# A change to a kernel

A Trainium2 kernel in Tile. Each change is traced through the code before it is run; then its result is given, and at the end why.

## The inputs

From the reference program:

~~~python
D_MODEL = 1024
BATCH = 1
SEQ = 1024
DEPTH = 1
CHUNK = 64
N_META = 16
ATTN_HEADS = 8
ATTN_HEAD_DIM = 64
ATTN_WIDTH = ATTN_HEADS * ATTN_HEAD_DIM
Q_BLOCK = 128
SSM_WIDTH = 512
SSM_GROUP = 16
SSM_GROUPS = SSM_WIDTH // SSM_GROUP
SSM_STATE = 64
D_FF = 2816
CONV_WIDTH = 3
RMS_EPS = 1e-6
SPLITS = (ATTN_WIDTH, 2 * ATTN_WIDTH, 3 * ATTN_WIDTH, 3 * ATTN_WIDTH + ATTN_HEADS,
          3 * ATTN_WIDTH + ATTN_HEADS + SSM_WIDTH)
IN_WIDTH = 3 * ATTN_WIDTH + ATTN_HEADS + SSM_WIDTH + 2 * D_MODEL
kernel_name = "hybrid_fox_s5_convffn_meta"
_drawn_inputs = setup_inputs
def setup_inputs(seed: int = 0) -> dict:
    key = jax.random.key(seed)
    ks = jax.random.split(key, 24)
    f32 = jnp.float32
    n = lambda k, shape, s: jax.random.normal(k, shape, f32) * s
    L = DEPTH
    log_dt = jax.random.uniform(ks[13], (L, SSM_GROUPS), f32, math.log(1e-3), math.log(1e-1))
    lam_im = jnp.broadcast_to(math.pi * jnp.arange(SSM_STATE, dtype=f32), (L, SSM_GROUPS, SSM_STATE))
    return {
        "x": jax.random.normal(ks[0], (BATCH, SEQ, D_MODEL), f32),
        "meta_tokens": n(ks[1], (N_META, D_MODEL), 1.0),
        "norm_mix_g": 1.0 + n(ks[2], (L, D_MODEL), 0.02),
        "w_in": n(ks[3], (L, D_MODEL, IN_WIDTH), D_MODEL ** -0.5),
        "b_forget": 2.0 + n(ks[4], (L, ATTN_HEADS), 0.5),
        "w_attn_out": n(ks[5], (L, ATTN_WIDTH, D_MODEL), ATTN_WIDTH ** -0.5),
        "ssm_lambda_re": -0.5 + n(ks[6], (L, SSM_GROUPS, SSM_STATE), 0.01),
        "ssm_lambda_im": lam_im + n(ks[7], (L, SSM_GROUPS, SSM_STATE), 0.01),
        "ssm_b_re": n(ks[8], (L, SSM_GROUPS, SSM_STATE, SSM_GROUP), (2 * SSM_GROUP) ** -0.5),
        "ssm_b_im": n(ks[9], (L, SSM_GROUPS, SSM_STATE, SSM_GROUP), (2 * SSM_GROUP) ** -0.5),
        "ssm_c_re": n(ks[10], (L, SSM_GROUPS, SSM_GROUP, SSM_STATE), SSM_STATE ** -0.5),
        "ssm_c_im": n(ks[11], (L, SSM_GROUPS, SSM_GROUP, SSM_STATE), SSM_STATE ** -0.5),
        "ssm_d": n(ks[12], (L, SSM_WIDTH), 1.0),
        "ssm_log_dt": log_dt,
        "w_glu": n(ks[14], (L, SSM_WIDTH, 2 * D_MODEL), SSM_WIDTH ** -0.5),
        "w_o": n(ks[15], (L, D_MODEL, D_MODEL), D_MODEL ** -0.5),
        "norm_ffn_g": 1.0 + n(ks[16], (L, D_MODEL), 0.02),
        "w_ffn_up": n(ks[17], (L, D_MODEL, 2 * D_FF), D_MODEL ** -0.5),
        "ffn_conv_w": n(ks[18], (L, CONV_WIDTH, 2 * D_FF), CONV_WIDTH ** -0.5),
        "ffn_conv_b": n(ks[19], (L, 2 * D_FF), 0.01),
        "w_ffn_down": n(ks[20], (L, D_FF, D_MODEL), D_FF ** -0.5),
        "norm_final_g": 1.0 + n(ks[21], (D_MODEL,), 0.02),
    }
def setup_inputs(seed=0):
    import zlib
    import numpy as np
    out = dict(_drawn_inputs(seed))
    spreads = {}
    factors = {'norm_mix_g': 6.29,
     'ssm_lambda_re': 8.0,
     'ssm_lambda_im': 2.953,
     'ssm_b_re': 4.144,
     'ssm_b_im': 4.179,
     'ssm_c_re': 4.199,
     'ssm_c_im': 4.172,
     'ssm_log_dt': 3.037,
     'norm_ffn_g': 4.012,
     'ffn_conv_b': 8.0,
     'norm_final_g': 2.747}
    for name, (base, spread) in spreads.items():
        noise = np.random.default_rng([zlib.crc32(name.encode()), seed]).standard_normal(out[name].shape)
        drawn = base * np.exp(spread * noise) if base else spread * noise
        out[name] = __import__('jax').numpy.asarray(drawn.astype(out[name].dtype))
    for name, factor in factors.items():
        out[name] = (out[name] * factor).astype(out[name].dtype)
    return out
~~~

## The kernel

This version passes the check below. Parts that the changes do not touch are left out, as marked.

~~~python
import math
from contextlib import ExitStack
import concourse.bass as bass
import concourse.tile as tile
from concourse import mybir
from concourse.masks import make_identity
from concourse._compat import with_exitstack
F = mybir.dt.float32
R = mybir.dt.float32r
I32 = mybir.dt.int32
BF = mybir.dt.bfloat16
AF = mybir.ActivationFunctionType
# ... lines 13 to 16 left out
P = 128
D = 1024
KD = D // P
META = 16
SEQ = 1024
L = META + SEQ
H = 8
DH = 64
AW = H * DH
SW = 512
G = 32
GC = 16
# ... lines 29 to 33 left out
LQ = L - T0
CH = 8
NCH = L // CH
GQ = G // 4
# ... lines 38 to 41 left out
TILES = [(0, META)] + [(META + P * i, P) for i in range(SEQ // P)]
# ... lines 43 to 45 left out
    def tile(self, shape, dtype, tag, **k):
        return self.tags.get(tag, self.rest).tile(shape, dtype, tag=tag, **k)
@with_exitstack
def block_kernel(ctx, tc, x, meta, xbt, x0t, g1t, w_q, w_k, w_v, w_f, w_u, w_g, b_f, w_ao, lam_d, bw_d, cw_d,
# ... lines 50 to 53 left out
    V, S, GP, PE, SY = nc.vector, nc.scalar, nc.gpsimd, nc.tensor, nc.sync
    def pool(stack, name, bufs=1, side=None, **k):
# ... lines 56 to 67 left out
        return pp.tile([P, 512], F, tag="mm", name="mm", bufs=3)
    def po_ps():
        return pp.tile([P, 512], F, tag="po", name="po", bufs=1)
# ... lines 71 to 76 left out
    def t_ps(name="tp"):
        return pp.tile([P, 512], F, tag="tp", name=name, bufs=2)
    ident = cp.tile([P, P], F, name="ident")
    make_identity(nc, ident)
    nhalf = cp.tile([P, 1], F, name="nhalf")
    one = cp.tile([P, 1], F, name="one")
# ... lines 83 to 88 left out
    o_d = dp.tile([AW, L], F, name="o_d")
# ... lines 90 to 107 left out
    def split_lo(eng, out_, src, hi):
        return eng.tensor_tensor(out_, src, hi.bitcast(F), ALU.subtract)
    late, n_act = [], [0]
    def lo_by_dma(lo, hi, src):
        S.activation(lo, hi.bitcast(F), AF.Copy, scale=-1.0)
        GP.dma_start(lo, src.bitcast(R), accum_op=ALU.add)
# ... lines 114 to 142 left out
        for _ in gen:
            pass
    def norm_factor(pl, src, n, bufs=10, sq=None, behind=None):
# ... lines 146 to 158 left out
        V.scalar_tensor_tensor(out=xs[:n], in0=src, scalar=rs[:n], in1=gB[:n], op0=ALU.mult, op1=ALU.mult)
    def to_feature(xs, n, dhi, dlo, col, bank=st_ps):
        los = []
        for hf in range(2):
            tp = bank()
# ... lines 164 to 171 left out
        return pp.tile([P, 512], F, tag="mm", name="mm", bufs=3)
    def seven(pl, A, B, kh, pieces, shift, top, bot):
# ... lines 174 to 176 left out
        st = []
# ... lines 178 to 207 left out
        for q in st:
# ... lines 209 to 218 left out
    def token_forms(k, whole, f, T):
# ... lines 220 to 228 left out
        for f_, t_ in zip((f3, f2, f1, f4), (T[2], T[1], T[0], T[3])):
            S.copy(t_[0], f_)
            split_lo(V, t_[1], f_, t_[0])
    turn = [0]
    def rot():
        turn[0] += 1
        return (t_ps, s_ps, t_ps, s_ps, po_ps)[turn[0] % 5]()
    xp = pool(ctx, "feat", side="left")
    xhi = xp.tile([P, KD, L], R, name="xhi")
    xlo = xp.tile([P, KD, L], R, name="xlo")
# ... lines 239 to 245 left out
    uraw = [wp.tile([P, 2, SW], F, tag="raw", name="uraw") for _ in range(2)]
    uraw += [sp.tile([P, 2, SW], F, tag="Tm", name="uraw", bufs=2) for _ in range(2)]
    uh = [wp.tile([P, 2, SW], R, tag=tag, name="uh") for tag in ("whi", "wlo") for _ in range(2)]
    xm = sp.tile([META, D], F, tag="tq", name="xm", bufs=3)
    xT = {0: [sp.tile([P, 4, UN], F, tag="tq", name="xa", bufs=3) for _ in range(2)]}
    g1T = n1.tile([P, KD], F, name="g1T")
    ld = S.dma_start(g1T, g1t)
    after(S.activation(nhalf, one, AF.Copy, scale=-0.5), ld)
    ssm_log, ssm_outs, ssm_loads, ssm_steps = ssm(tc, after, sp, sio, st_ps, ident, u_d, y_d, lam_d, bw_d, cw_d, d_sk, l_dt)
    queue = []
    def load(dst, src):
        queue.append(SY.dma_start(dst, src))
# ... lines 258 to 264 left out
    def load_block(b, tag):
        xT[b] = [sp.tile([P, 4, UBLK[b][1]], F, tag=tag, name="xT", bufs=2) for _ in range(2)]
# ... lines 267 to 270 left out
        tag, bufs = ("Gm", 2) if i in (5, 6) else ("sy", 3)
# ... lines 272 to 277 left out
    us2, ul2 = (sp.tile([P, 2, n, SW if n == 2 else NCH], dt, tag=tag, name=nm, bufs=1)
                for n, dt, tag, nm in ((CH, F, "pd", "usb"), (2, R, "pc", "ul")))
    ul = [sio.tile([P, 2, SW], R, tag="U", name="ul", bufs=2) for _ in range(2)] + [ul2[:, i] for i in range(2)]
    st_u = ExitStack()
    up = pool(st_u, "uproj", side="left")
    us = [up.tile([P, CH, NCH], F, tag="usb", name="usb", bufs=2) for _ in range(2)]
    us += [us2[:, i] for i in range(2)]
    def part(ps, m, k, t, n):
# ... lines 286 to 291 left out
    head = []
# ... lines 293 to 299 left out
    def factors(b):
        tp = t_ps()
        t0, n_ = UBLK[b]
        for i in TB[b]:
            t, n = TILES[i]
            rs = norm_factor(n1, place[i][:n], n, behind=head[0])
            rb = rbs[:n, i % 3]
            V.tensor_copy(rb, rs[:n].broadcast_to([n, P]))
            PE.transpose(tp[:, t - t0:t - t0 + n], rb, ident[:n, :n])
        S.copy(spread[b], tp[:, :n_])
# ... lines 310 to 321 left out
    def u_product(b, m):
        ps = mm_ps()
        for k in range(KD):
            part(ps, m, k, *UBLK[b])
# ... lines 326 to 329 left out
    first = [mm_ps() for _ in range(4)]
    for k0, n in FIRST:
        j, sl = k0 // 2, slice(k0 % 2, k0 % 2 + n)
        for k in range(k0, k0 + n):
            features(0, k)
        cp_ = S.copy(uh[j][:, sl], uraw[j][:, sl])
        split_lo(V, ul[j][:, sl], uraw[j][:, sl], uh[j][:, sl])
        for m in range(4):
            for k in range(k0, k0 + n):
                part(first[m], m, k, 0, UN)
    head.append(cp_)
# ... lines 341 to 354 left out
    for b in (2, 3):
        last = normed_features(b)[1]
        if b == 2:
            gate0 = [(sio if tag == "sy" else sp).tile([P, KD, P], dt, tag=tag, name="g0", bufs=n)
                     for dt, tag, n in ((F, "Tm", 2), (R, "sy", 3), (R, "Tm", 2))]
# ... lines 360 to 362 left out
        else:
            late.append(last)
        if b == 3:
            for q in (0, 1):
                factors(q)
            for q in (0, 1):
                cp_, last = normed_features(q)
            late.append(cp_)
# ... lines 371 to 373 left out
    for m in range(4):
        ub = us[m][:, :, :rs01.shape[1] // CH]
        after(V.tensor_tensor(ub, ub, by_chunks(rs01), ALU.mult), last)
# ... lines 377 to 382 left out
    next(ssm_steps)
    after(ssm_log[n_log], ready)
    ssm_in, ssm_out, ssm_chain = next(ssm_steps)
    chains = {}
    def begin(q):
        ssm_in(q)
        chains[q] = ssm_chain(q)
        next(chains[q])
# ... lines 391 to 397 left out
    wf = fp.tile([P, KD, 64], R, name="wf")
# ... lines 399 to 403 left out
    split_lo(GP, wf[:, :, 32:32 + H], fraw, wf[:, :, :H])
# ... lines 405 to 407 left out
    okeep = {}
    def gate_chunk(i, pl, tanh):
# ... lines 410 to 425 left out
        if tanh:
            GP.tensor_scalar(gs, gs, 0.5, 0.5, ALU.mult, ALU.add)
            if pl is not gp_ and i == KD - 1:
                okeep["g"] = gs
# ... lines 430 to 437 left out
    def advance(q):
        while n_gate[0] < BEHIND[q]:
            next(gates)
# ... lines 441 to 443 left out
    def forget():
# ... lines 445 to 447 left out
        for t, n in BLK:
# ... lines 449 to 452 left out
            for r, a in ((0, 0), (32, HL)):
                lo, up_ = max(t, a), min(t + n, a + HL)
                if lo < up_:
                    sl, ri = slice(lo - a, up_ - a), slice(r, r + H)
# ... lines 457 to 460 left out
    def forget_steps(fl_, fx, ct, behind):
        after(V.scalar_tensor_tensor(out=fx, in0=fl_, scalar=-1.0, in1=fl_, op0=ALU.mult, op1=ALU.max), behind)
        for k_ in (dict(func=AF.Exp, scale=-1.0), dict(func=AF.Ln, bias=one[:FR])):
# ... lines 464 to 467 left out
        V.scalar_tensor_tensor(out=fx, in0=fl_, scalar=0.0, in1=fx, op0=ALU.min, op1=ALU.subtract)
        V.tensor_tensor_scan(fl_, one[:FR].broadcast_to([FR, HL]), fx, 0.0, ALU.mult, ALU.add)
# ... lines 470 to 477 left out
    after(ssm_log[n_log], last)
    begin(1)
    for q in range(4):
        next(chains[q])
# ... lines 482 to 487 left out
        if q == 1:
            next(ssm_steps)
# ... lines 490 to 496 left out
    def qk_tiles(pr):
        return {n: qps[pr % 2].tile([P, L], R, tag=n, name=n) for n in ("q0", "q1", "k0", "k1", "kl")}
    def project_qk(pr, t_, between=None):
        order = [None]
        for w in range(2):
            whi, wlo = wchunk((w_q, w_k)[w][pr], KD, GP, act=pr == 0)
            for t, n in BLK:
                ps = mm_ps()
                yield from dense_steps(ps[:, :n], whi, wlo, xhi[:, :, t:t + n], xlo[:, :, t:t + n], KD)
                s_ = slice(t, t + n)
                p0, p1 = ps[:64, :n], ps[64:, :n]
                if w == 0:
                    S.copy(t_["q0"][:64, s_], p0)
                    S.copy(t_["q1"][64:, s_], p1)
                    split_lo(V, t_["q0"][64:, s_], p0, t_["q0"][:64, s_])
                    split_lo(V, t_["q1"][:64, s_], p1, t_["q1"][64:, s_])
                else:
                    c0 = S.copy(t_["k0"][:64, s_], p0)
                    if order[0] is not None:
                        after(c0, order[0])
                    after(S.copy(t_["k1"][64:, s_], p1), c0)
                    after(S.copy(t_["k0"][64:, s_], p0), c0)
                    c0 = S.copy(t_["k1"][:64, s_], p1)
                    if between is not None and t + n < L:
                        next(between)
                        order[0] = between.send(c0)
                    split_lo(V, t_["kl"][:64, s_], p0, t_["k0"][:64, s_])
                    split_lo(V, t_["kl"][64:, s_], p1, t_["k1"][64:, s_])
        if between is not None:
            next(between)
# ... lines 527 to 531 left out
    zs = [[pl.tile([P, 2, L], R, name=f"z{w}{r}") for w in "hl"] for r, pl in enumerate((zqa, zqc))]
    T3, T2, T1 = ([zqb.tile([P, 2, TH], R, name=f"z{i}{w}") for w in "hl"] for i in (3, 2, 1))
# ... lines 534 to 538 left out
    def load_z():
        zts = []
        for m in range(4):
# ... lines 542 to 546 left out
            zts.append(zt)
        def split_z(m):
# ... lines 549 to 551 left out
            cut = split_lo(V, zl, zts[m][:, :, :w_], zh)
# ... lines 553 to 556 left out
        def part(r, h_, k):
            return zts[2 * r + k][:, :, NC2 * h_:NC2 * h_ + NC2]
        T4 = zblock(0, 1)
        for k in range(2):
            fa, fb = (gz["cg"].tile([P, L], F, tag="cg", name="zf", bufs=2) for _ in range(2))
            f1, f2, f3, f4 = (fold(f_[:, TH * q:TH * q + TH]) for f_ in (fa, fb) for q in range(2))
            after(V.tensor_tensor(f1, part(0, 1, k), part(0, 0, k), ALU.subtract), ssm_log[-1])
            after(GP.tensor_tensor(f3, part(1, 1, k), part(0, 1, k), ALU.subtract), ssm_outs[7])
            V.tensor_tensor(f2, part(1, 1, k), f1, ALU.subtract)
            V.tensor_tensor(f4, part(1, 0, k), f2, ALU.subtract)
            for f_, t_ in zip((fa, fa, fb, fb), (T1, T2, T3, T4)):
                q = 0 if t_ is T1 or t_ is T3 else TH
                hi, lo = t_[0][:, k], t_[1][:, k]
                after(S.copy(hi, f_[:, q:q + TH]), ssm_outs[6])
                split_lo(V, lo, f_[:, q:q + TH], hi)
            last_z = split_z(2 + k)
        return T4, last_z
    def glu(i):
# ... lines 575 to 579 left out
        def split_q(src):
# ... lines 581 to 583 left out
            split_lo(GP if n_used[0] % 7 in (5, 6) else V, t_[:, 1], src, t_[:, 0])
# ... lines 585 to 595 left out
    def gate(i, gs, ms, cg, behind=None):
        for q in range(3):
            sl = slice(342 * q, 342 * q + 342)
            sg = S.activation(cg[:, sl], cg[:, sl], AF.Sigmoid)
            if behind is not None:
                after(sg, behind)
            GP.tensor_tensor(cg[:, sl], cg[:, sl], gs[:, sl], ALU.mult)
            last = V.tensor_tensor(ms[:, sl], ms[:, sl], cg[:, sl], ALU.mult)
        SY.dma_start(m_d[P * i:P * i + P], ms)
        return last
# ... lines 606 to 610 left out
    for q in range(4):
        t_ = wp.tile([P, 2, 2, 2, P], R, tag="wlo" if q % 2 else "whi", name="ops")
        slots += [t_[:, 0], t_[:, 1]]
    t_ = zp.tile([P, 2, 2, 2, P], R, name="ops")
# ... lines 615 to 622 left out
    vt = vp.tile([P, len(TILES), H, P], R, name="vt")
    GP.memset(vt[:, 0].bitcast(F), 0.0)
    st_wv = ExitStack()
    wvp = pool(st_wv, "wv", side="left")
    wvh = wvp.tile([P, KD, AW], R, name="wvh")
    wvl = wvp.tile([P, KD, AW], R, name="wvl")
    def value_weights(q):
# ... lines 630 to 636 left out
        sl = slice(2 * q, 2 * q + 2)
        cp_ = S.copy(wvh[:, sl], raw)
        split_lo(V, wvl[:, sl], raw, wvh[:, sl])
        return cp_
    def values():
# ... lines 642 to 646 left out
        ahead = {c: lead(mm_ps(), *TILES[c]) for c in (1, 2)}
        for c, (t, n) in [*enumerate(TILES)][1:] + [(0, TILES[0])]:
            ps = ahead.get(c) or mm_ps()
            o = ps[:n]
            if c == 0:
                stacked(ps, vstk, wvh, wvl)
                mv = wvp.tile([32 + META, AW], F, name="mv")
# ... lines 654 to 656 left out
                p3 = mv.rearrange("p (h d) -> p h d", d=DH)
                for r in (0, 32):
                    S.copy(vt[r:r + n, c, :, :DH], p3[r:r + n])
                    split_lo(V, vt[r:r + n, c, :, DH:], p3[r:r + n], vt[r:r + n, c, :, :DH])
                continue
            else:
                if c not in ahead:
# ... lines 664 to 666 left out
            p3 = o.rearrange("p (h d) -> p h d", d=DH)
            S.copy(vt[:n, c, :, :DH], p3)
            split_lo(V, vt[:n, c, :, DH:], p3, vt[:n, c, :, :DH])
    firsts = [value_weights(q) for q in range(4)]
    gate(*last_glu, behind=firsts[3])
    vstk = stack(wvp, 0, META)
# ... lines 673 to 678 left out
    qps.append(pool(st_k, "qkB", side="left"))
    ap = pool(st_a, "attn", side="left")
    tm = ap.tile([P, META + 256], R, name="tm")
    GP.memset(tm.bitcast(F), 0.0)
    KS = [META + P * c for c in range(len(TILES))]
    qzero = [[ap.tile([P, P], R, name=f"qz{e}{j}") for j in range(2)] for e in range(2)]
# ... lines 685 to 687 left out
    pinned, shared = [None], []
    def pin(inst):
        if pinned[0] is not None:
            after(inst, pinned[0])
        pinned[0] = inst
        return inst
    def scores(t_, e, c, fb):
        t, n = TILES[c]
        kc = KS[c]
        Qs, Ks = t_[f"q{e}"], t_[f"k{e}"]
        hr = slice(64 * e, 64 * e + 64)
        m_ = max(n, 32)
        dg = kc - n
        qz = qzero[e][c % 2]
        GP.tensor_copy(qz[hr, :m_], Qs[hr, t:t + m_].bitcast(F))
        fm = ap.tile([P, P], F, tag="fm", name="fm", bufs=2)
        GP.affine_select(out=fm[:n, :n], in_=fb[:n, dg:kc], pattern=[[-1, n]],
                         compare_op=ALU.is_ge, fill=-1e30, base=0, channel_multiplier=1)
        pt = shared.pop() if c == 1 else ap.tile([P, L], F, tag="pt", name="pt", bufs=4)
        if c == 0:
            shared.append(pt)
            pt = pt[:, L - META:]
        mx = ap.tile([P, 6], F, tag="mx", name="mx", bufs=4)
        low = 3e38
        nb = -(-kc // 512)
        w = -(-kc // nb // 8) * 8
        ns = 0
        for b in range(nb):
            a0, a1 = b * w, min(kc, b * w + w)
            ps = s_ps()
            pin(PE.matmul(ps[:m_, :a1 - a0], Qs[:, t:t + m_], Ks[:, a0:a1], start=True, stop=False))
            pin(PE.matmul(ps[:m_, :a1 - a0], qz[:, :m_], t_["kl"][:, a0:a1], start=False, stop=True))
            for lo, hi, src in ((a0, min(a1, dg), fb), (max(a0, dg), a1, None)):
                if hi <= lo:
                    continue
                s_ = fb[:n, lo:hi] if src is not None else fm[:n, lo - dg:hi - dg]
                V.tensor_tensor_reduce(out=pt[:n, lo:hi], in0=ps[:n, lo - a0:hi - a0], in1=s_, scale=-0.125,
                                       scalar=low, op0=ALU.add, op1=ALU.min, accum_out=mx[:n, ns:ns + 1])
                low = mx[:n, ns:ns + 1]
                ns += 1
        nm = mx[:, 4:]
        S.activation(pt[:n, :kc], pt[:n, :kc], AF.Exp, bias=low, scale=-1.0, accum_out=nm[:n, 0:1])
# ... lines 730 to 793 stand in the diff
    GAN = len(QBLK) * 3 * KD
    stream = iter(())
    quota = [0.0, 0.0]
    marks = []
    def take(n):
        for _ in range(n):
            mm = next(stream, None)
            if mm is not None:
                pin(mm)
    def fill(part):
        quota[0] += quota[1] * part
        n = int(quota[0])
        quota[0] -= n
        take(n)
    def chain_(*gens):
        for g_ in gens:
            yield from g_
    def o_block(k, h_):
        return w_o[512 * k:512 * k + 512, 512 * h_:512 * h_ + 512]
    def out_weight_sums(i, first):
        steps = [[(3, o_block(0, 0), False), (1, o_block(0, 1), False)],
                 [(3, o_block(0, 1), True), (1, o_block(1, 1), True)],
                 [(2, to_d[3], False)], [(2, o_block(1, 1), True)], [(5, to_d[2], False)], [(5, o_block(1, 0), True)]]
        for p, src, more in steps[i] if i < len(steps) else ():
            d_ = GP.dma_start(to_d[p], src, accum_op=ALU.add) if more else SY.dma_start(to_d[p], src)
            after(d_, first)
    NP = H // 2
    shapes = [((0, 1, 2) if c == 1 else (c, c + 1), e) for c in range(1, len(TILES), 2) for e in range(2)]
    units = [(pr, cs, e) for pr in range(NP) for cs, e in shapes]
    mm_n[1] = False
    tiles_of, fbs, pts_of, obs = {0: qk}, {}, {}, {}
    last_pair = NP - 1
    def fill_of(pr):
        gens, cnt = [], 0
        if pr < last_pair:
            tiles_of[pr + 1] = qk_tiles(pr + 1)
            gens.append(project_qk(pr + 1, tiles_of[pr + 1]))
            cnt += QKN
        for i in range(sum(GA[:pr]), sum(GA[:pr + 1])):
            gens.append(gate_chunk(i, ap, True))
            cnt += GAN
        return chain_(*gens), cnt
    def spare_tiles():
        spare = qk_tiles(last_pair + 1)
        okeep[last_pair] = (spare["q0"], spare["q1"])
        okeep[0] = (spare["k0"], spare["k1"])
        of = spare["kl"].bitcast(F)
        SY.dma_start(of, o_d[:P])
        S.copy(spare["k0"], of)
        split_lo(GP, spare["k1"], of, spare["k0"])
    def scores_of(u, which):
        if u >= len(units):
            return
        pr, cs, e = units[u]
        if which == 0 and cs[0] == 0:
            if e == 0 and pr == last_pair:
                spare_tiles()
            fb = ap.tile([P, L], F, tag="fb", name="fb", bufs=2)
            SY.dma_start(fb, f_d[2 * pr + e].partition_broadcast(P))
            fbs[pr, e] = fb
        pts_of.setdefault(u, [])
        for c in (cs[:-1] if which == 0 else cs[-1:]):
            pts_of[u].append(scores(tiles_of[pr], e, c, fbs[pr, e]))
    stream, cnt = fill_of(0)
    take(24)
    cnt -= 24
# ... lines 860 to 892 stand in the diff
        SY.dma_start(dbg["o_d"], o_d)
    mm_n[1] = True
    st_o = ExitStack()
    mp = pool(st_o, "merged", side="right")
    merged = [mp.tile([P, LQ], F, tag=f"mr{i}", name=f"mr{i}") for i in range(KD)]
    st_m = ExitStack()
    mg = pool(st_m, "mergein", side="left")
    for m in (1, 2):
        of = merged[KD - m]
        S.dma_start(of, o_d[P * m:P * m + P, T0:])
        okeep[m] = mg.tile([P, LQ], R, name=f"ohi{m}"), mg.tile([P, LQ], R, name=f"olo{m}")
        S.copy(okeep[m][0], of)
        split_lo(V, okeep[m][1], of, okeep[m][0])
    added = []
    def side_loads(i):
        ga = None
        if i < KD - 1:
            ga = mg.tile([P, LQ], F, tag="ga", name="ga", bufs=2)
            SY.dma_start(ga, g_d[P * i:P * i + P])
        ld = SY.dma_start(merged[i], m_d[P * i:P * i + P])
        if i > 2:
            after(ld, added[i - 3])
        return ga
    def flat(t_):
        return t_.rearrange("p k n -> p (k n)")
    MINUS = (1, 2, 3, 6)
    JOINS = {4: 0, 5: 1, 6: 3}
    own_w = {0: (0, 0), 4: (1, 0), 6: (1, 1)}
    featq = [[flat(t_)[:, 2048 * q + 512 * w:2048 * q + 512 * w + 512] for w in range(4)]
             for t_ in (xhi, xlo) for q in range(4)]
    slots_of = {0: featq[:4], 4: featq[4:], 5: featq[:4], 2: featq[4:], 3: featq[:4]}
    wr = {}
    def out_weights(p, q, pl, tag, bufs=2):
        t_ = pl.tile([P, 2, 512], F, tag=tag, name="wr", bufs=bufs)
        src = (o_block(*own_w[p]) if p in own_w else to_d[p])[256 * q:256 * q + 256]
        ld = SY.dma_start(t_, src.rearrange("(c p) d -> p c d", p=P))
        if p == 4:
            after(ld, added[2 + 2 * q])
        for i in range(2):
            wr[p, 2 * q + i] = t_[:, i], src[P * i:P * i + P]
    def out_forms(p, j):
        a11, a21, a12, a22 = (merged[4 * k + j][:, 2 + 512 * h_:514 + 512 * h_] for k in range(2) for h_ in range(2))
        sub, add = ALU.subtract, ALU.add
# ... lines 936 to 946 left out
        split_lo(GP if p in (0, 4, 5) else V, slot[1], a_, slot[0])
        b_, src = wr.pop((p, j))
        S.copy(slot[2], b_)
        if p in (0, 4):
            split_lo(V, slot[3], b_, slot[2])
# ... lines 952 to 954 left out
    for mm in gate_chunk(KD - 1, mg, True):
        tc.add_manual_dep(mm.ins, marks[-1].ins.name, mybir.DependencyInfo(
            mybir.DependencyClass.NoSync, mybir.DependencyReason.DATA), reason="reserve")
    os_ = [(m, *(o[:, -LQ:] for o in okeep[m])) for m in (0, 3, 1, 2)]
    for i in range(KD):
        ga = ga0 if i == 0 else side_loads(i)
        ga = ga if i < KD - 1 else okeep["g"]
# ... lines 962 to 965 left out
        for t, n in QBLK:
            ps = mm_ps()
            for m, oh, ol in os_:
                PE.matmul(ps[:, :n], whi[:, m, :], oh[:, t:t + n], start=(m == 0), stop=False)
                PE.matmul(ps[:, :n], whi[:, m, :], ol[:, t:t + n], start=False, stop=False)
                PE.matmul(ps[:, :n], wlo[:, m, :], oh[:, t:t + n], start=False, stop=(m == 2))
            V.tensor_tensor(ga[:, t:t + n], ps[:, :n], ga[:, t:t + n], ALU.mult)
        added.append(V.tensor_tensor(mi, mi, ga, ALU.add))
# ... lines 974 to 979 left out
    u2t = [n2.tile([P, 2, 512], F, tag="xs", name="u2", bufs=2) for _ in range(2)]
    u2 = [t_[:, i] for t_ in u2t for i in range(2)]
    hm = n2.tile([2, D], F, name="hm")
    mstk = n2.tile([P, 12, 64], R, name="mstk")
# ... lines 984 to 990 left out
    small = [sm_.tile([P, 4, 512], R, name=f"op{q}") for q in range(4)]
# ... lines 992 to 997 left out
    split_lo(GP, mstk[:, :, 32:34], md, mstk[:, :, :2])
    HALF = [slice(0, 512), slice(512, D)]
    def meta_product(ps, q, p, start=True, stop=True):
        for i, (_, _, bh, bl) in enumerate(slots_of[p]):
            PE.matmul(ps[:64], mstk[:, 4 * q + i], bh, start=start and i == 0, stop=False, skip_group_check=True)
            PE.matmul(ps[:64], mstk[:, 4 * q + i], bl, start=False, stop=stop and i == 3, skip_group_check=True)
# ... lines 1004 to 1007 left out
    SETS = ((m_ps, m_ps, m_ps, po_ps), (s_ps, t_ps, s_ps, t_ps))
    held = {}
    def out_product(p, t):
# ... lines 1011 to 1015 left out
        to = {0: u2[t], 1: bot[:, r_], 2: u2[t], 3: bot[:, r_], 4: top[:, l_], 5: bot[:, l_], 6: top[:, r_]}[p]
        ts_ = slice(P * t, P * t + P)
        for i, (ah, al, bh, bl) in enumerate(slots_of[p]):
            k_ = dict(skip_group_check=True)
# ... lines 1020 to 1029 left out
    def normed(c, dst, n):
# ... lines 1031 to 1037 left out
        to_feature(xs, n, xhi, xlo, TILES[c][0] if c else T0)
# ... lines 1039 to 1045 left out
    def ring():
        t_ = rp.tile([P, 2, KH, P], R, tag="sw", name="sw", bufs=8)
        return t_[:, 0], t_[:, 1]
    def split_q(src):
        hi, lo = ring()
        S.copy(hi, src)
        split_lo(V, lo, src, hi)
# ... lines 1053 to 1055 left out
    def glue(g_, v_, c):
        S.activation(g_, g_, AF.Silu)
        (V if c == NFF - 1 else GP).tensor_tensor(v_, v_, g_, ALU.mult)
# ... lines 1059 to 1069 left out
        GP.tensor_tensor(g_[:, l_], v_[:, r_], e_[:, l_], ALU.add)
        GP.tensor_tensor(e_[:, r_], v_[:, r_], e_[:, r_], ALU.subtract)
        GP.tensor_tensor(g_[:, r_], g_[:, l_], v_[:, l_], ALU.subtract)
        for p, t_ in ((1, e_[:, l_]), (2, g_[:, l_]), (3, e_[:, r_]), (6, g_[:, r_])):
# ... lines 1074 to 1079 left out
    def plain_steps(c, parts=(QBLK,), ws={}):
# ... lines 1081 to 1085 left out
        for part, (m, tag) in ((part, mt) for part in parts for mt in halves):
            if m not in ws:
                ws[m] = pair_weights(m)
            if part is parts[0]:
                res[tag] = conv_out(m, tag)
            w2, o = ws[m], res[tag]
            for t, n in part:
                w = min(n, SEQ - t)
                ps = mm_ps()
                sl = slice(T0 + t, T0 + t + w + 2)
# ... lines 1096 to 1100 left out
                o_ = o[:, t:t + w]
                S.activation(o_, ps[:, :w], AF.Identity, bias=cwc(3, m), scale=cwc(0, m))
                for j in (1, 2):
                    V.scalar_tensor_tensor(out=o_, in0=ps[:, j:w + j], scalar=cwc(j, m), in1=o_,
# ... lines 1105 to 1124 left out
    for p in (0, 4, 1, 5, 2, 3, 6):
# ... lines 1126 to 1137 left out
        if p == 0:
            xy = t_ps()
# ... lines 1140 to 1142 left out
        elif p == 4:
            xy = t_ps()
# ... lines 1145 to 1162 left out
    for t in range(4):
        next(first_pair)
# ... lines 1165 to 1173 left out
    T = [[tq.tile([P, KH, NH], R, name=f"t{i}{w}") for w in "hl"] for i in range(4)]
    sums = []
    def combine(a, b, op):
        f_ = rp.tile([P, KH, P], F, tag="sf", name="sf", bufs=2)
        sums.append(GP.tensor_tensor(f_, a, b, op))
# ... lines 1179 to 1207 left out
    def block_pair(c):
# ... lines 1209 to 1216 left out
        for h_, m, tag in ((hg, NFF + c, "og"), (hv, c, "ov")):
# ... lines 1218 to 1222 left out
            res.append(o)
# ... lines 1224 to 1233 left out
    small = [down1.tile([P, 4, 512], R, name=f"op{q}") for q in range(4)]
# ... lines 1235 to 1238 left out
    groups = [(8, 9), (7, 0, 1), (2, 3, 4), (5, 6, 10)]
    turn_of = {j: n for n, j in enumerate(j for grp in groups for j in grp)}
# ... lines 1241 to 1245 left out
    def behind(ld, j):
        if h_load and j in groups[1]:
            after(ld, h_load[-1])
    LAST = NFF // 2 - 1
    FROM = {0: (0, 0), 4: (1, 0), 5: (1, 1)}
    def load_form(p, j):
        t_ = dpool[turn_of[j] % 4 // 2].tile([P, 512], F, tag={0: "a00", 4: "a01", 1: "a10", 2: "a11", 5: "a00", 3: "a01", 6: "a10"}[p],
                                    name="ar", bufs=2)
# ... lines 1254 to 1259 left out
        behind(SY.dma_start(t_, src), j)
        return t_
    def load_pair(j):
        for k in range(2):
            c0 = P * (2 * j + k)
            for h_ in range(2):
                behind(SY.dma_start(raw_tile(j, k, h_), a_d[c0:c0 + P, 512 * h_:512 * h_ + 512]), j)
    def forms(p, j):
        b_ = down1.tile([P, 512], F, tag="w", name="wr", bufs=8)
        behind(SY.dma_start(b_, w_block(*own_w[p], j) if p in own_w else t_d[p][P * j:P * j + P]), j)
# ... lines 1270 to 1284 left out
        slot = ops.pop(0)
        eng = GP if p in (0, 4, 5) else V
        for q, src in ((0, a_), (2, b_)):
            hi = S.copy(slot[q], src)
            if first_copy and j in groups[0] and p >= 5:
                after(hi, first_copy[1])
            cut = split_lo(eng, slot[q + 1], src, slot[q])
            if first_add and eng is V and j in groups[0] and p > 2:
                after(cut, first_add[1 if p == 3 else 3])
            if eng is V and j in groups[-1] and p == 6:
# ... lines 1295 to 1298 left out
    def banks(g, p):
        if p in JOINS:
            return held[JOINS[p]]
        held[p] = [b() for b in SETS[(g + (p == 1 or p == 2 and g == len(groups) - 1)) % 2]]
# ... lines 1303 to 1315 left out
    LEFT, RIGHT = slice(0, 512), slice(512, D)
# ... lines 1317 to 1320 left out
    def store(c, cols, eng=SY, src=None):
        eng.dma_start(out[P * c:P * c + P, cols], hs[c][:, cols] if src is None else src)
# ... lines 1323 to 1331 left out
    def row_done(c, cols, evicted, more=False):
        s_, sq_ = square(c, cols)
        inst = evicted
        if squared and squared[0][0] != c:
            c1, s1 = squared.pop()
# ... lines 1337 to 1342 left out
            powered.append((c1, rs))
        if len(powered) > 1 and not more:
            right_half(*powered.pop(0), inst)
        squared.append((c, s_))
    def rows_end(c):
# ... lines 1348 to 1354 left out
        after(sc_, right_half(*powered.pop(0), va_))
        left_half(c, rs, S)
        store(c, RIGHT)
        right_half(*powered.pop(0), sc_)
    def product(g, p, slots, first, last):
# ... lines 1360 to 1362 left out
        parts = [(t, whole) for t in range(4)]
        if last and p in (3, 6):
            parts[3:] = [(3, (0, 288)), (3, (288, 224))]
# ... lines 1366 to 1368 left out
        for t, (c0, n) in parts:
            bk = held["end"] if last and p in (3, 6) and c0 else bks[t]
# ... lines 1371 to 1373 left out
            ts_ = slice(P * t, P * t + P)
            ps = bk[:, c0:c0 + n]
            for i, (ah, al, bh, bl) in enumerate(slots):
                k_ = dict(skip_group_check=True)
# ... lines 1378 to 1381 left out
            if first and p == 0:
                first_copy.append(S.copy(to, ps))
            elif first and p in (1, 5):
                S.activation(to, ps, AF.Copy, scale=-1.0 if p in MINUS else 1.0)
            else:
                first_add.append(V.tensor_tensor(to, to, ps, ALU.subtract if p in MINUS else ALU.add))
            if g == 2 and p == 3:
                GP.dma_start(bot, h_d[P * (4 + t):P * (4 + t) + P], accum_op=ALU.add)
            if last and p == 6:
                row_done(t, slice(512 + c0, 512 + c0 + n), first_add[-1], t == 3)
                if t == 3 and c0:
                    rows_end(t)
                continue
            if last and n == 288:
                continue
            if not last:
                continue
# ... lines 1399 to 1401 left out
            if p in (5, 3):
                after(add_square(*sums_.pop(0)), first_add[-1])
            if p == 4:
                sums_.append((t, square(t, l_)[0]))
            elif p == 5:
                sums_.append((4 + t, square(4 + t, l_)[0]))
# ... lines 1408 to 1411 left out
    ORDER = (0, 4, 1, 2, 5, 3, 6)
    items = [(g, p) for g in range(len(groups)) for p in ORDER]
    turns = items[:-len(ORDER)] + [(len(groups) - 1, p) for p in (0, 2, 4, 1, 5, 3, 6)]
    items[-len(ORDER):] = [(len(groups) - 1, p) for p in (0, 1, 2, 4, 5, 3, 6)]
# ... lines 1416 to 1450 left out
def ssm(tc, after, sp, sio, s_ps, ident, u_d, y_d, lam_d, bw_d, cw_d, d_sk, l_dt):
    nc = tc.nc
    V, S, GP, PE, SY = nc.vector, nc.scalar, nc.gpsimd, nc.tensor, nc.sync
# ... lines 1454 to 1460 left out
        log.append(V.scalar_tensor_tensor(out=o, in0=a, scalar=c, in1=b, op0=op0, op1=op1))
    bufs = dict(Gm=2, Tm=2, Wi=2, U=2, tq=3, sy=3, wr=2, wi=2, dt8=1, ta=1, tb=1, pc=1, pd=1, dg=1)
# ... lines 1463 to 1477 left out
    def rest():
# ... lines 1479 to 1503 left out
        def both(t_, shape):
# ... lines 1505 to 1519 left out
        a, th = ath[:, 0], ath[:, 1]
# ... lines 1521 to 1529 left out
        cs, t1 = sm(W2), sm(W)
# ... lines 1531 to 1551 left out
        pr, pi = pw[:, 0], pw[:, 1]
# ... lines 1553 to 1568 left out
        for _ in range(3):
# ... lines 1570 to 1637 left out
        def output_tables(qt, pl=None):
            g0, bcx, bcp = views(qt)
            Gm = pl.tile([P, GQ, CH + 1, GC], F, tag="Gm", name="Gm", bufs=1) if pl else big("Gm", [P, GQ, CH + 1, GC])
            tm = big("tq", [P, GQ, CH + 1, GC], "tm")
# ... lines 1642 to 1675 left out
        def chain(qt):
# ... lines 1677 to 1716 left out
            _, Gm, Tm = state.pop(qt)
# ... lines 1718 to 1758 left out
def kernel(**inputs):
# ... lines 1760 to 1766 left out
    for name, a in _laid_out(**inputs).items():
        a = _np.ascontiguousarray(a)
        arrays[f"in_{name}_dram"] = a
        args.append(nc.dram_tensor(f"in_{name}_dram", a.shape, _mybir.dt.from_np(a.dtype), kind="ExternalInput").ap())
    for i, (shape, dtype) in enumerate(_OUTS):
        dt = _mybir.dt.from_np(_np.dtype(dtype))
        args.append(nc.dram_tensor(f"out_{i}_dram", shape, dt, kind="ExternalOutput").ap())
# ... lines 1774 to 1777 left out
~~~

## The check

Each version is built for the chip and then run in the instruction-level simulator with its race detector on. The run must end, and the outputs must be finite and agree with the reference within bounds. A version can fail by a data race, a semaphore race, a deadlock, NaN or inf, wrong values, a read of memory that it has not written, or a refusal by the build. The simulator fills memory that was never written with NaN and refuses most reads of bytes that still belong to an earlier tile. Tile gives a tile its slot at its first write; tiles of one tag take their slots in the order in which the code first writes them, while other ready work may be reordered; a deadlock over slots is found when the kernel is built.

## Change 1, to the kernel above

~~~diff
--- before.py
+++ after.py
@@ -730,64 +730,79 @@
         V.reciprocal(nm[:n, 1:2], nm[:n, 0:1])
         GP.tensor_scalar(pt[:n, :kc], pt[:n, :kc], nm[:n, 1:2], 1.0, ALU.mult, ALU.mult)
         return pt
-    def pv(h, cs, pts, ob, ahead, behind):
-        e = h % 2
+    def steps_of(u):
+        pr, cs, e = units[u]
+        h, pts = 2 * pr + e, pts_of[u]
         off = 0 if cs[0] else META
         cs, main = (cs[1:], pts[1:]) if off else (cs, pts)
         w = off + 256
-        po = po_ps()
         groups = [(j, j + 1) for j in range(1, cs[-1], 2)]
+        bank = []
         def order(grp):
             return grp[::-1] if grp[-1] > cs[0] else grp
-        def meta_keys():
+        def meta_turns():
             tp = t_ps()
-            o = 0
-            for p_ in pts:
-                n = P if p_ in main else META
-                pin(PE.transpose(tp[:META, o:o + n], p_[:n, :META], ident[:n, :n]))
-                o += n
-            S.copy(tm[:META, :w], tp[:META, :w])
-            split_lo(V, tm[32:32 + META, :w], tp[:META, :w], tm[:META, :w])
-        def turn(grp):
-            tp = t_ps()
-            z = 0
-            for gi, kk in enumerate(order(grp)):
-                for ci, p_ in enumerate(main):
-                    k0 = TILES[kk][0]
-                    o = (2 * gi + ci) * P
-                    if kk > cs[ci]:
-                        z = o + P
-                        continue
-                    pin(PE.transpose(tp[:, o:o + P], p_[:, k0:k0 + P], ident))
-            th = ap.tile([P, 512], R, tag="th", name="th", bufs=2)
-            tl = ap.tile([P, 512], R, tag="tl", name="tl", bufs=2)
-            S.copy(th[:, z:], tp[:, z:])
-            split_lo(V, tl[:, z:], tp[:, z:], th[:, z:])
-            return th, tl
-        part = 1 / (1 + len(groups))
-        meta_keys()
-        nxt = turn(groups[0])
-        ahead()
-        fill(part)
-        marks.append(pin(PE.matmul(po[:, :w], vt[:, 0, h, :], tm[:, :w], start=True, stop=False,
-                                   skip_group_check=True)))
-        for g_, grp in enumerate(groups):
-            th, tl = nxt
-            if g_ + 1 < len(groups):
-                nxt = turn(groups[g_ + 1])
+            def one(p_, o, n):
+                return lambda: PE.transpose(tp[:META, o:o + n], p_[:n, :META], ident[:n, :n])
+            def split():
+                S.copy(tm[:META, :w], tp[:META, :w])
+                split_lo(V, tm[32:32 + META, :w], tp[:META, :w], tm[:META, :w])
+            head = [one(pts[0], 0, META)] if off else []
+            return head + [one(p_, off + P * ci, P) for ci, p_ in enumerate(main)], split
+        def meta_products():
+            bank.append(po_ps())
+            return [lambda: PE.matmul(bank[0][:, :w], vt[:, 0, h, :], tm[:, :w], start=True, stop=False,
+                                      skip_group_check=True)]
+        def of(grp):
+            parts = []
+            def turns():
+                tp = t_ps()
+                todo, z = [], 0
+                for gi, kk in enumerate(order(grp)):
+                    for ci, p_ in enumerate(main):
+                        o, k0 = (2 * gi + ci) * P, TILES[kk][0]
+                        if kk > cs[ci]:
+                            z = o + P
+                        else:
+                            todo.append(lambda o=o, p_=p_, k0=k0: PE.transpose(tp[:, o:o + P], p_[:, k0:k0 + P],
+                                                                               ident))
+                def split():
+                    th = ap.tile([P, 512], R, tag="th", name="th", bufs=2)
+                    tl = ap.tile([P, 512], R, tag="tl", name="tl", bufs=2)
+                    S.copy(th[:, z:], tp[:, z:])
+                    split_lo(V, tl[:, z:], tp[:, z:], th[:, z:])
+                    parts.extend((th, tl))
+                return todo, split
+            def products():
+                th, tl = parts
+                low, high = [], []
+                for gi, kk in enumerate(order(grp)):
+                    q0 = P if kk > cs[0] else 0
+                    a, b = off + q0, slice(gi * 256 + q0, gi * 256 + 256)
+                    last = grp == groups[-1] and gi == 1
+                    low.append(lambda kk=kk, a=a, b=b: PE.matmul(
+                        bank[0][:DH, a:w], vt[:, kk, h, :DH], tl[:, b], start=False, stop=False,
+                        skip_group_check=True))
+                    high.append(lambda kk=kk, a=a, b=b, last=last: PE.matmul(
+                        bank[0][:, a:w], vt[:, kk, h, :], th[:, b], start=False, stop=last, skip_group_check=True))
+                return low + high
+            return turns, products
+        def evict():
+            ob = obs[cs[-1]]
+            o_ = ob[64 * e:64 * e + 64, :w]
+            S.copy(o_, bank[0][64:, :w])
+            V.tensor_tensor(o_, bank[0][:64, :w], o_, ALU.add)
+            if e == 0:
+                return
+            t = TILES[cs[0]][0] - off
+            if pr == last_pair:
+                oh, ol = okeep[pr]
+                S.copy(oh[:, t:t + w], ob[:, :w])
+                split_lo(V, ol[:, t:t + w], ob[:, :w], oh[:, t:t + w])
             else:
-                behind()
-            fill(part)
-            for gi, kk in enumerate(order(grp)):
-                last = kk == order(groups[-1])[-1]
-                q0 = P if kk > cs[0] else 0
-                for t_ in (th, tl):
-                    mk = pin(PE.matmul(po[:, off + q0:w], vt[:, kk, h, :], t_[:, gi * 256 + q0:gi * 256 + 256],
-                                       start=False, stop=last and t_ is tl, skip_group_check=True))
-            marks.append(mk)
-        o_ = ob[64 * e:64 * e + 64, :w]
-        S.copy(o_, po[64:, :w])
-        V.tensor_tensor(o_, po[:64, :w], o_, ALU.add)
+                SY.dma_start(o_d[P * pr:P * pr + P, t:t + w], ob[:, :w])
+        return [(u, t_, p_, evict if k == len(groups) else None)
+                for k, (t_, p_) in enumerate([(meta_turns, meta_products)] + [of(g_) for g_ in groups])]
     GA = [2, 1, 1, 3]
     UW = {2: 1.2, 4: 1.0, 6: 0.95, 8: 0.9}
     QKN = 2 * len(BLK) * 3 * KD
@@ -860,33 +875,63 @@
     for u, n in ((0, 14), (1, 14)):
         scores_of(u, 0)
         take(n // 2)
-        if u == 0:
-            scores_of(u, 1)
+        scores_of(u, 1)
         take(n - n // 2)
         cnt -= n
-    for u, (pr, cs, e) in enumerate(units):
-        if cs[0] == 0 and e == 0:
-            if pr:
-                stream, cnt = fill_of(pr)
-            weight = sum(2 * UW[x] for x in UW)
-            quota[0] = 0.0
-        quota[1] = cnt * UW[cs[-1]] / weight
-        if 0 < pr < 3 and e == 0:
-            out_weight_sums(4 * (pr - 1) + (cs[-1] - 2) // 2, marks[-1])
-        if e == 0:
-            obs[cs] = ap.tile([P, META + 256], F, tag="ob", name="ob", bufs=1)
-        pv(2 * pr + e, cs, pts_of.pop(u), obs[cs], lambda: scores_of(u + 1, 1), lambda: scores_of(u + 2, 0))
-        if e == 1:
-            t, w = TILES[cs[0]][0], sum(TILES[c][1] for c in cs)
-            if pr == last_pair:
-                oh, ol = okeep[pr]
-                S.copy(oh[:, t:t + w], obs[cs][:, :w])
-                split_lo(V, ol[:, t:t + w], obs[cs][:, :w], oh[:, t:t + w])
-            else:
-                SY.dma_start(o_d[P * pr:P * pr + P, t:t + w], obs[cs][:, :w])
-        if (cs, e) == shapes[-1]:
-            for mm in stream:
-                pin(mm)
+    n_steps = [1 + cs[-1] // 2 for _, cs, _ in units]
+    ends = [sum(n_steps[:u + 1]) - 1 for u in range(len(units))]
+    steps = {}
+    def turns(k):
+        if k > ends[-1]:
+            return [], None
+        if k not in steps:
+            u = next(u for u, last in enumerate(ends) if k <= last)
+            for n, st in enumerate(steps_of(u)):
+                steps[ends[u] - n_steps[u] + 1 + n] = st
+        return steps[k][1]()
+    def ahead(k):
+        for which in range(2):
+            if k + 2 - which in ends:
+                scores_of(ends.index(k + 2 - which) + 2, which)
+    for k in range(2):
+        todo, split = turns(k)
+        for t_ in todo:
+            pin(t_())
+        split()
+    ahead(-1)
+    for k in range(ends[-1] + 1):
+        u, _, products, evict = steps[k]
+        pr, cs, e = units[u]
+        if u == 0 or k == ends[u - 1] + 1:
+            if cs[0] == 0 and e == 0:
+                if pr:
+                    for mm in stream:
+                        pin(mm)
+                    stream, cnt = fill_of(pr)
+                weight = sum(2 * UW[x] for x in UW)
+                quota[0] = 0.0
+            quota[1] = cnt * UW[cs[-1]] / weight
+            if 0 < pr < 3 and e == 0:
+                out_weight_sums(4 * (pr - 1) + (cs[-1] - 2) // 2, marks[-1])
+            if e == 0:
+                obs[cs[-1]] = ap.tile([P, META + 256], F, tag="ob", name="ob", bufs=1)
+        todo, split = turns(k + 2)
+        mul = products()
+        if len(mul) > 1:
+            both = [mk for n in range(4) for mk in (todo[n:n + 1] + mul[n:n + 1])]
+        else:
+            both = todo + mul
+        for mk in both:
+            mk = pin(mk())
+        marks.append(mk)
+        if split:
+            split()
+        if evict:
+            evict()
+        ahead(k)
+        fill(1 / n_steps[u])
+    for mm in stream:
+        pin(mm)
     st_a.close()
     st_v.close()
     if "o_d" in dbg:
~~~

### Trace

1. Hunks in order.
 - `pv(...)` is removed. `steps_of(u)` returns a list of steps: one meta step, then one per key pair. It touches `tp` (PSUM, 2 slots), `po` (PSUM, 1), `th`/`tl` (2 each), `tm` (one fixed tile) and `ob` (1).
 - The value products now send `tl` only through `vt[:, kk, h, :DH]` into `bank[0][:DH, a:w]`. Only `th` uses all 128 columns.
 - The start-up loop scores both parts of units 0 and 1, touching `pt` (4), `fb` (2), `mx` (4) and `fm` (2).
 - The driver runs over steps `k`: transposes of step k+2 interleave with products of step k. Scoring moves to `ahead(k)`. The stream is drained at the next pair's first step.

2. Step numbering. Shapes are (0,1,2), (3,4), (5,6), (7,8), each with e=0 and e=1. `n_steps` = `1 + cs[-1] // 2` gives 2, 3, 4, 5. `groups` = `range(1, cs[-1], 2)` has 1, 2, 3, 4 entries, so the returned lists have 2, 3, 4, 5 steps. `ends` begins 1, 3, 6, 9, 13, 17, 22, 27, and the pattern repeats. Key `ends[u] - n_steps[u] + 1 + n` gives 0,1 then 2,3 then 4,5,6. The numbering agrees.

3. Are `pts_of[u]` lists complete when `steps_of(u)` copies `pts[1:]`? Units 0 and 1 are complete before the driver. At `ahead(-1)`, 1 is in `ends`, so `scores_of(2, 0)` runs; `ahead(0)` runs `scores_of(2, 1)`. Unit 2 starts at step 4, first requested by `turns(4)` in loop k=2. In general, unit u+2's second part comes at k = ends[u]-1 and its first turns at k = ends[u+1]-1, at least two loops later. Near the end `scores_of` returns for `u >= len(units)`, and `turns(k)` returns `[], None`. The lists are always full.

4. Could four `pt` slots deadlock? c=0 and c=1 share one tile (`shared.pop()`), so a unit takes two tiles. Units 0 and 1 fill all four. The fifth is first written in `scores_of(2, 0)`, after `turns(0)` and `turns(1)` have emitted every transpose of unit 0. Middle trip: unit 4's first part is scored at k=ends[2]-2=4, and loop 4 has just issued `turns(6)`, unit 2's last. Unit 4's second tile follows at k=5. Thus the slot's readers always precede its new writer, on the pinned PE order as well. No cycle results.

5. Shared tile contents: c=0 uses `pt[:, L - META:]`, columns 1024 to 1039; c=1 writes columns 0 to 143. These are disjoint. `one(pts[0], 0, META)` reads `p_[:16, :16]` of that view, written by c=0.

6. `th`/`tl` with two slots and look-ahead of two. In loop k the live tiles belong at most to k and k+1. All products of k are emitted before `split()` first writes the tile for k+2, which, where k and k+1 both hold a tile, then waits for the slot of k. Loop 0: step 0 is meta, step 1 has one `th`; `turns(2)` is meta. Loop 1: products of step 1, then `turns(3)` splits into the other slot. A unit of five steps runs with two alternating. `parts` is filled by the split two loops before `products()` unpacks it. The look-ahead fits.

7. `tm` is one tile. For a two-step unit at k0, the next meta split is in loop k0 itself, for k0+2. It comes after `both` has emitted the meta product of k0, and Tile orders that write after the read. Columns `:w` are rewritten for each unit, and the unused rows stay zero from `GP.memset(tm.bitcast(F), 0.0)`. No stale value is read.

8. PSUM. `po` has one slot; `bank.append(po_ps())` happens at the unit's first step, one loop after the earlier unit's `evict()`. `tp` has two slots; each is read by its split before the next-but-one is written. Initially `turns(0)` and `turns(1)` take one each.

9. Accumulation. The meta product has `start=True` on all 128 rows and columns `:w`. The Trainium skill's PSUM page says the later start-less matmuls then add where the bits are set; a 64-row output touches only quadrants 0 and 1, whose bits for these columns are set. The interleaved transposes write `tp`, another bank, so their clearing does not reach `po`. Last group, cs (7,8): order (8,7). gi=0 has q0=128, z=128, so only columns 128 onward of `th` are written and `b` starts at 128. gi=1 covers all and is the final high product with `stop=True`. No unwritten column is read.

10. Is the arithmetic still right? High gives vhi·th in rows 0-63 and vlo·th in rows 64-127; low adds vhi·tl to rows 0-63. `evict` adds both halves. Only vlo·tl vanishes, a product of two residuals. Elsewhere in the kernel, three-product sums drop the same term (`oh`/`ol`), so the size is negligible against fp32-like splits.

11. Late binding: `kk`, `a`, `b`, `last`, `o`, `p_`, `k0` are lambda defaults; `one` makes its own scope; `tp`, `tl`, `th` are per call. `both` takes `range(4)`, and transposes and products number at most four each. The last entry is always a product, so `marks[-1]` stays a product.

12. Are next-pair `q`/`k` tiles written before `scores_of` reads them? Unit (7,8), e=0 triggers the next pair's first scoring at `ahead(ends[u]-2)`, after two of five fills. The fraction left is (0.9/8.1)(3/5 + 1), about 18%. With three blocks each (`LQ` in 342s; 1040 columns need at least three), the projection is 144 of 216 matmuls, and about 178 are issued. Pair 0 is further ahead still. `BLK` itself is left out, though four blocks would give 192 of 264, with about 217 issued. The writes come first.

13. `fb`: the third tile replaces e=0 of the old pair, whose (7,8) scores were emitted earlier. `spare_tiles` replaces pair 2's tiles after all of pair 2's scores are emitted; `o_d[:P]` was stored during pair 0. `fill_of(pr)` writes tiles over pair pr-1, whose scores are all emitted.

14. `ob`: made at e=0's first step, keyed `cs[-1]`, read by `evict` under the same key. For the stripped (1,2), t = 16-16 = 0 and w = 272; otherwise t is the tile's start and w = 256. One slot serializes on the store or the two copies. The final stream drain precedes `st_a.close()`.

15. Weighing. No fault was found. The riskiest new access is the fifth `pt` write from `ahead(-1)`, closed by the start-up loop `for t_ in todo: pin(t_())` over both steps of unit 0. Residual risk lies in left-out lines (`after`, `gate_chunk`). The forecast is a pass.

Verdict before the run: it passes the check (chance of passing: 86 in 100).

### Result

The version passed the check. It also gave the right result on a Trainium2 chip.

## Why change 1 passed

A near version read memory that it had not written, or went out of bounds:

~~~text
RuntimeError: Attempt to read data for psum tensor tp_4365 (id: 166) accessed memory that's potentially conflicting with
  - tp_4335 (line 78, id: 163)
~~~

From that version to this one:

~~~diff
--- before.py
+++ after.py
@@ -876,6 +876,5 @@
         scores_of(u, 0)
         take(n // 2)
-        if u == 0:
-            scores_of(u, 1)
+        scores_of(u, 1)
         take(n - n // 2)
         cnt -= n
~~~

The easiest place to break is start-up. `ahead(k)` calls `scores_of(ends.index(k + 2 - which) + 2, which)`, so it only ever scores unit 2 and later. Units 0 and 1 depend wholly on the loop `for u, n in ((0, 14), (1, 14))`, where the unguarded `scores_of(u, 1)` supplies the third entry of `pts_of[u]`, the one for c=2.

The near version kept `if u == 0:`, so unit 1 never got its tile for c=2. `pts_of[1]` then held two entries, `main` held one, and `zip`-free `enumerate(main)` raised nothing. `turns(2)` wrote columns 0 to 143 of its `tp`. Its split then reads `tp[:META, :w]` with w = 272, so columns 144 to 271 were unwritten in that tile.

The message fits: a read of `tp_4365` met bytes still belonging to `tp_4335`, an earlier tile. The likely reader is the `S.copy` in unit 1's meta split, although the message names no instruction. Unit 1's key-pair split in step 3 would read unwritten columns as well. The deciding rule, that the simulator refuses most reads of bytes that still belong to an earlier tile, comes from the checker's description and the message; the short list comes from the code.

The trace in hindsight. Step 3 decided it: "Units 0 and 1 are complete before the driver" is the fact whose absence broke the near version, and the `ends` counts of step 2, on which it rests, recompute (1, 3, 6, 9, 13, 17, 22, 27). Step 9 checked for unwritten columns only in the last group of cs (7,8), not in unit 1's meta turn. Step 15 named the fifth `pt` write as riskiest; the near run points instead at unit 1's second scoring. Step 12 rested on the left-out `BLK`; its 178 of 216 and 217 of 264 recompute. The result settles, for the version run, the doubts left over `BLK`, `after` and `gate_chunk`; the chip run also gave the right result.

To carry over. When a loop is turned into a look-ahead pipeline, list the first units that its steady-state producer never reaches and check that the start-up code produces every part of them, especially where a consumer loops over a list and then reads a fixed width.
